# A change to a kernel

A Trainium2 kernel in raw Bass. Each change is traced through the code before it is run; then its result is given, and at the end why.

## The inputs

From the reference program:

~~~python
D_MODEL = 1024
BATCH = 1
SEQ = 512
DEPTH = 1
HEAD_DIM = 64
NSA_HEADS = 8
NSA_KV_HEADS = 2
NSA_GROUP = NSA_HEADS // NSA_KV_HEADS
SB_HEADS = 8
CMP_LEN = 32
CMP_STRIDE = 16
CMP_HIDDEN = 256
SEL_LEN = 64
SEL_TOPK = 4
WINDOW = 512
Q_BLOCK = 128
N_BUCKETS = 32
MAX_DISTANCE = 128
D_FF = 4 * D_MODEL
EPS = 1e-6
NEG = -1e30
FORCE_BONUS = 1e4
NSA_Q_W = NSA_HEADS * HEAD_DIM
NSA_KV_W = NSA_KV_HEADS * HEAD_DIM
SB_W = SB_HEADS * HEAD_DIM
SPLITS = (NSA_Q_W, 6 * NSA_KV_W, 3 * NSA_HEADS, 3 * SB_W, 2 * D_MODEL)
IN_COLS = sum(SPLITS)
kernel_name = 'hybrid_nsa_stickbreaking_block'
_drawn_inputs = setup_inputs
def setup_inputs(seed: int = 0) -> dict:
    key = jax.random.key(seed)
    ks = jax.random.split(key, 20)
    def nrm(k, shape, scale):
        return jax.random.normal(k, shape, jnp.float32) * scale
    flat_in = CMP_LEN * HEAD_DIM
    return {
        'x': nrm(ks[0], (BATCH, SEQ, D_MODEL), 1.0),
        'norm_attn': 1.0 + nrm(ks[1], (DEPTH, D_MODEL), 0.1),
        'w_in': nrm(ks[2], (DEPTH, D_MODEL, IN_COLS), D_MODEL ** -0.5),
        'rel_bias': nrm(ks[3], (N_BUCKETS, NSA_HEADS), 0.5),
        'cmp_k_pe': nrm(ks[4], (DEPTH, CMP_LEN, HEAD_DIM), 0.1),
        'cmp_k_w1': nrm(ks[5], (DEPTH, flat_in, CMP_HIDDEN), flat_in ** -0.5),
        'cmp_k_b1': nrm(ks[6], (DEPTH, CMP_HIDDEN), 0.02),
        'cmp_k_w2': nrm(ks[7], (DEPTH, CMP_HIDDEN, HEAD_DIM), CMP_HIDDEN ** -0.5),
        'cmp_v_pe': nrm(ks[8], (DEPTH, CMP_LEN, HEAD_DIM), 0.1),
        'cmp_v_w1': nrm(ks[9], (DEPTH, flat_in, CMP_HIDDEN), flat_in ** -0.5),
        'cmp_v_b1': nrm(ks[10], (DEPTH, CMP_HIDDEN), 0.02),
        'cmp_v_w2': nrm(ks[11], (DEPTH, CMP_HIDDEN, HEAD_DIM), CMP_HIDDEN ** -0.5),
        'w_up_nsa': nrm(ks[12], (DEPTH, NSA_Q_W, D_MODEL), NSA_Q_W ** -0.5),
        'w_up_sb': nrm(ks[13], (DEPTH, SB_W, D_MODEL), SB_W ** -0.5),
        'w_out': nrm(ks[14], (DEPTH, D_MODEL, D_MODEL), D_MODEL ** -0.5),
        'norm_mlp': 1.0 + nrm(ks[15], (DEPTH, D_MODEL), 0.1),
        'w_ff1': nrm(ks[16], (DEPTH, D_MODEL, D_FF), D_MODEL ** -0.5),
        'w_ff2': nrm(ks[17], (DEPTH, D_FF, D_MODEL), D_FF ** -0.5),
        'norm_final': 1.0 + nrm(ks[18], (D_MODEL,), 0.1),
    }
def setup_inputs(seed=0):
    import zlib
    import numpy as np
    out = dict(_drawn_inputs(seed))
    spreads = {}
    factors = {'cmp_k_pe': 24.838, 'cmp_k_b1': 64.0, 'cmp_v_pe': 3.828, 'cmp_v_b1': 8.0}
    for name, (base, spread) in spreads.items():
        noise = np.random.default_rng([zlib.crc32(name.encode()), seed]).standard_normal(out[name].shape)
        drawn = base * np.exp(spread * noise) if base else spread * noise
        out[name] = __import__('jax').numpy.asarray(drawn.astype(out[name].dtype))
    for name, factor in factors.items():
        out[name] = (out[name] * factor).astype(out[name].dtype)
    return out
~~~

## The kernel

This version passes the check below. Parts that the changes do not touch are left out, as marked.

~~~python
import math
from contextlib import ExitStack
import numpy as np
import concourse.bass as bass
from concourse import mybir
F32 = mybir.dt.float32
F32R = mybir.dt.float32r
BF16 = mybir.dt.bfloat16
U32 = mybir.dt.uint32
ALU = mybir.AluOpType
ACT = mybir.ActivationFunctionType
AX = mybir.AxisListType
P = 128
T = 512
D = 1024
KT = D // P
RT = T // P
DH = 64
H = 8
G = 2
HG = H // G
PAIRS = 4
CL, CS = 32, 16
NC = (T - CL) // CS + 1
CM = 256
CI = CL * DH // P
NB = T // 64
TOPK = 4
BUCKETS = 32
FT = 4 * D // P
QF = 4
EPS = 1e-6
ALL = slice(0, P)
GROUP = [slice(0, DH), slice(DH, P)]
HALF = [slice(0, T // 2), slice(T // 2, T)]
BIG = 1e30
FORCE = 1e4
P_CK, P_CV, P_V, P_KS, P_KW, P_QN = 0, 1, 2, 4, 5, 6
P_SV, P_SQK, P_GM = 10, 14, 22
P_UP = P_GM + 16
P_OUT = P_UP + 8
P_FF = P_OUT + 8
FF_ORDER = [(1, 0), (1, 1), (2, 0), (1, 2), (2, 1), (1, 3), (2, 2), (2, 3)]
NPANEL = P_FF + 8 * len(FF_ORDER)
RING = 4
GM_IN_ATT = 12
GM_SB = 4
UNITS = PAIRS * 2 * G * RT
SB_BEFORE = [24, 8] + [12] * 6
SB_BEHIND = [12, 4] + [0] * 6
NS_AHEAD = 8
NS_LAST = 9
NS_PRODUCTS = [0, 0, 24 - NS_AHEAD] + [2, 4, 3, 4, 4, 4, 3, 4] * 7 + [2, 4, 3, 4, 4] + [8, 6, 4, 0, 0]
def gate_steps():
    steps, made = {}, NS_AHEAD
    for i, n in enumerate(NS_PRODUCTS):
        made += n
        while len(steps) < made // 24:
            steps[len(steps)] = i + 1
    return {i: [GM_SB + 1 + j for j in steps if steps[j] == i] for i in steps.values()}
CMP_TRANSPOSE = [0, 2, 5, 7]
# ... lines 62 to 96 left out
USE = bank_plan()
GATE_STEPS = gate_steps()
# ... lines 99 to 112 left out
def later_use(name, i):
    b, use = USE[name]
    bi, per_i = USE[name[:-1] + (name[-1] + RING,)]
    assert b == bi
    return [b, use + (per_i - use) * i]
def ff_use(stage, n, q, i):
    b, use = USE[("ff", stage, n)]
    bq, per_q = USE[("ff", stage + 2, n)]
    bi, per_i = USE[("ff", stage, n + RING)]
    assert b == bq == bi
    return [b, use + (per_q - use) * q + (per_i - use) * i]
def unit(u):
    run, r = divmod(u, RT)
    p, bg = divmod(run, 2 * G)
    return p, bg // G, bg % G, r, run
def block_kernel(nc, xT, panels, w_gn, norms, rel_bias, pe, w1, b1, w2, onehot, cst, outT):
    with ExitStack() as ctx:
        top = [nc.sbuf_base + (-nc.sbuf_base) % 64]
        fence = ctx.enter_context(nc.sbuf_tensor("arena", [P, (nc.sbuf_usable_end - top[0] - 256) // 4], F32))
        limit = nc.sbuf_usable_end
        def place(name, shape, dt=F32, at=None):
            size = int(np.prod(shape[1:])) * (2 if dt == BF16 else 4)
            size += (-size) % 64
            start = top[0] if at is None else at
            if at is None:
                top[0] += size
            assert start + size <= limit, (name, start + size - limit)
            return nc.alloc_sbuf_tensor_at(name, shape, dt, offset=start)
        def sem(name):
            return ctx.enter_context(nc.semaphore(name))
# ... lines 143 to 167 left out
        nv = place("nv", [P, RT, 2, P])
        at_g = top[0]
        hank = place("hank", [P, PAIRS, G, T])
        at_gm = top[0]
        gm = place("gm", [P, GM_IN_ATT, T])
        small = top[0]
        ident = place("ident", [P, P])
        tables = place("tables", [P, 2 * NB + 1 + NB])
# ... lines 176 to 178 left out
        negtri = place("negtri", [P, P], F32R)
        negones = place("negones", [P, P], F32R)
        ident_r = place("ident_r", [P, P], F32R)
        diag_r = place("diag_r", [P, P], F32R)
# ... lines 183 to 191 left out
        rec = place("rec", [P, 4])
        at_pct = top[0]
        pct = place("pct", [P, G, T])
        at_odd = top[0]
        sq_lo = [sq_l, place("sq_l_odd", [P, PAIRS, T], F32R)]
        ckv = place("ckv", [P, 2, T], at=at_pct)
        xs = place("xs", [P, KT, T], at=at_gm)
        x2 = [place(f"x2{i}", [P, G, T], at=at_gm + 4096 * i) for i in range(2)]
        bm = [place(f"bm{i}", [P, CI, G * 32], at=at_gm + 8192 + 4096 * i) for i in range(2)]
        oneh = place("oneh", [BUCKETS + 1, 2 * T], at=at_gm + 16384)
        vec = place("vec", [H, 2 * T], at=at_gm + 20480)
        hid = place("hid", [P, CM], at=at_gm + 21504)
        hidTk = place("hidTk", [P, 2, G, 32], at=at_gm + 18432)
        hidTv = place("hidTv", [P, 2, G, 4, 32], at=at_gm + 18944)
        kc32 = place("kc32", [P, G, 32], at=at_gm + 20992)
        dmat = place("dmat", [P, H, 56], at=at_gm + 22528)
        c_t = place("c_t", [P, H, NC], at=at_gm + 8192)
        c_p = place("c_p", [P, 2, H, 32], at=at_gm + 9216)
        c_g = place("c_g", [P, 2, H, 32], at=at_gm + 11264)
        c_m = place("c_m", [P, 4, H], at=at_gm + 13312)
        c_s = place("c_s", [P, G, 40], at=at_gm + 13440)
        c_i = place("c_i", [P, G, NB], at=at_gm + 13760)
        c_8 = place("c_8", [P, G, NB], at=at_gm + 13824)
        c_x = place("c_x", [P, G, NB], U32, at=at_gm + 13888)
        c_f = place("c_f", [P, G, NB], at=at_gm + 13952)
        c_e = place("c_e", [P, G, NB, TOPK], at=at_gm + 14016)
        c_k = place("c_k", [P, G, NB], at=at_gm + 14272)
        w1s = [place("w1k", [P, CI, CM], at=at_g), place("w1v", [P, CI, CM], at=at_sbk)]
        sqt = place("sqt", [P, 2, T], at=at_sbq)
        sqs = place("sqs", [P, T], at=at_sbq + 4096)
        dts = place("dts", [55, H, P], at=at_sbq + 6144)
        relx = place("relx", [BUCKETS + 1, H], at=at_sbq + 10240)
        pes = place("pes", [P, 2, CI], at=at_sbq + 10304)
        b1s = place("b1s", [P, CM], at=at_sbq + 10496)
        w2k = place("w2k", [P, 2, 2, DH], at=at_sbq + 12544)
        w2v = place("w2v", [P, 2, DH], at=at_sbq + 13568)
        cstb = place("cstb", [P, 2 * P + 2 * T], at=at_sbv)
        gns = place("gns", [P, KT, 3 * H], at=at_sbv + 5632)
        VW = 2 * P + 3 * H
        vw_h = place("vw_h", [P, KT, VW], F32R, at=at_q)
        vw_l = place("vw_l", [P, KT, VW], F32R, at=at_q + 4 * KT * VW)
        kd1 = place("kd1", [P, 2, T], F32R, at=tmp_at)
        sq_odd[1] = place("sq_odd1", [P, T], F32R, at=tmp_at)
        KOFF = [0, T, 2 * T, T + 3 * P]
        KLEN = [T - P * k for k in range(RT)]
        SBW = 2 * T + 2 * P
        behind_gm = at_gm + 2048 * GM_SB
        at_ew = [at_g, at_g + 5120, at_g + 10240, behind_gm + 5120]
        ew = [place(f"ew{i}", [P, SBW], at=at_ew[i]) for i in range(4)]
        sp_h = [place(f"sp_h{i}", [P, SBW], F32R, at=behind_gm + 10240 * (1 - i)) for i in range(2)]
        sp_l = [place(f"sp_l{i}", [P, SBW], F32R, at=at_ew[i]) for i in range(4)]
        ns = [place(f"ns{i}", [P, T], at=at_odd + 2048 * i) for i in range(4)]
        ptp = [place(f"pt{i}", [P, RT + 1, T], at=at_sbk + 10240 * i) for i in range(2)]
        def probs(run, k):
            if run % 2 == 0:
                return ptp[run // 2 % 2][:, k, P * k:T]
            return ptp[run // 2 % 2][:, RT - k, 0:T - P * k]
        def probs_tile(run, r):
            t = ptp[run // 2 % 2]
            if run % 2 == 0:
                return t[:, 0:r + 1, P * r:P * r + P]
            last = t[:, RT, P * r:P * r + P]
            return bass.AP(last.tensor, last.offset, [list(last.ap[0]), [-(T + P), r + 1], [1, P]])
        gm2 = place("gm2", [P, 16 - GM_IN_ATT, T], at=at_g)
        mx = [place(f"mx{i}", [P, T], at=at_sbk + 16384 + 2048 * i) for i in range(4)]
        x_res = place("x_res", [P, KT, T], at=at_sbk)
        h2h = place("h2h", [P, KT, T], F32R, at=at_q)
        h2l = place("h2l", [P, KT, T], F32R, at=at_q + 16384)
        r_h = place("r_h", [P, 2 * 8, T], F32R, at=at_sbv)
        r_l = place("r_l", [P, 2 * 8, T], F32R, at=at_sbv + 32768)
        fin_sq = place("fin_sq", [P, 2, T], at=after_kept)
        fin_ss = place("fin_ss", [P, T], at=after_kept + 4096)
        bank = [ctx.enter_context(nc.psum_tensor(f"bank{i}", [P, T], F32)) for i in range(8)]
        full = [sem(f"bank{i}_full") for i in range(8)]
        free = [sem(f"bank{i}_free") for i in range(8)]
        def where(name):
            return name if isinstance(name, list) else USE[name]
        def claim(eng, name):
            b, n = where(name)
            if not (isinstance(n, int) and n == 0):
                eng.wait_ge(free[b], n)
            return bank[b]
        def filled(ins, name):
            ins.then_inc(full[where(name)[0]], 1)
        def result(eng, name):
            b, n = where(name)
            eng.wait_ge(full[b], n + 1)
            return bank[b]
        def emptied(ins, name):
            ins.then_inc(free[where(name)[0]], 1)
        def stored(eng, name):
            b, n = where(name)
            eng.wait_ge(free[b], n + 1)
# ... lines 285 to 298 left out
        q_twice, k_twice = sem("stick_queries_twice"), sem("keys_twice")
        zc, ze, zl, zs = sem("z_clamped"), sem("z_exp"), sem("z_log"), sem("softplus")
        zh, zlo, c_acc = sem("softplus_hi"), sem("softplus_lo"), sem("stick_sums")
        o_hi = sem("mixer_out_hi")
        s_exp, s_rec, s_nrm, s_pv = sem("scores_exp"), sem("sum_reciprocal"), sem("probs_ready"), sem("sparse_pv")
# ... lines 304 to 307 left out
        vf = nc.dram_tensor("bias_by_distance", [H, 2 * T], F32, kind="Internal").ap()
        def gate_tile(i):
            return gm[:, i, :] if i < GM_IN_ATT else gm2[:, i - GM_IN_ATT, :]
        SB_A = [(0, 0, T), (1, T, 2 * T), (2, 2 * T, SBW)]
        def stick_pv_done(eng, h):
            result(eng, ("osb", h // 2))
        def sparse_pv_done(eng, run):
            p, br = divmod(run // 2, 2)
            if br:
                result(eng, ("ons", p))
            else:
                eng.wait_ge(s_pv, p + 1)
        def token_pairs(eng, i):
            stored(eng, ("pan", i))
            for g in range(G):
                src = ckv[64 * g:64 * g + 64, i, :]
                eng.dma_start(x2[i][0:64, g, :], src).then_inc(x2_in[i], 16)
                eng.dma_start(x2[i][64:128, g, 0:T - 1], src[:, 1:T]).then_inc(x2_in[i], 16)
        block = ctx.enter_context(nc.Block())
        @block.sync
        def _(sp):
            def panel(p, i=0):
                if p >= RING:
                    sp.wait_ge(w_used, p - RING + 1 + RING * i)
                sp.dma_start(wraw[p % RING][:], panels[p + RING * i].rearrange("p (k m) -> p k m", k=8)).then_inc(w_in[p % RING], 16)
            def panel_loop(first, last):
                rounds = (last - first) // RING
                with sp.Fori(0, rounds) as i:
                    for j in range(RING):
                        panel(first + j, i)
                for p in range(first + RING * rounds, last):
                    panel(p)
# ... lines 340 to 363 left out
            for q in range(PAIRS):
                stick_pv_done(sp, H - 1 if q >= 2 else H - 3)
                sp.dma_start(hank[:, q], bass.AP(vf.tensor, 3 * P + 2 * T * q, [[1, P], [HG * 2 * T, G], [1, T]])).then_inc(hank_in[q], 16)
            panel_loop(P_GM + GM_SB + 4, P_UP + RING)
            sparse_pv_done(sp, 4 * PAIRS - 1)
# ... lines 369 to 378 left out
        def _(pool):
            def low(p, i=0):
                s = p % RING
                pool.wait_ge(w_hi, p + 1 + RING * i)
                nc.gpsimd.tensor_tensor(wlo[:, s], wraw[s][:], whi[:, s].bitcast(F32), ALU.subtract).then_inc(w_lo, 1)
            for got, done, half in ((first_hi, first_lo, slice(0, 4)), (w_hi, w_lo, slice(4, 8))):
                pool.wait_ge(got, 1)
                nc.gpsimd.tensor_tensor(wlo[:, 0, half], wraw[0][:, half], whi[:, 0, half].bitcast(F32), ALU.subtract).then_inc(done, 1)
            low(1)
            for c in range(2):
                pool.wait_ge(w_hi, P_V + c + 1)
                nc.gpsimd.tensor_tensor(vw_l[:, :, P * c:P * c + P], wraw[P_V + c][:], vw_h[:, :, P * c:P * c + P].bitcast(F32), ALU.subtract).then_inc(w_lo, 1)
            low(4)
            rounds = (NPANEL - 1) // RING
# ... lines 393 to 398 left out
        def _(act):
            A = nc.scalar.activation
            def exp_and_ln():
                nc.scalar.preload_act_table_set("natural_log_exp_and_others")
# ... lines 403 to 406 left out
            def split(p):
                s = p % RING
                act.wait_ge(w_in[s], 16 * (p // RING + 1))
                if p >= RING:
                    result(act, panel_product(p - RING))
                A(whi[:, s], wraw[s][:], ACT.Copy).then_inc(w_hi, 1)
            def split_half(p, half):
                s = p % RING
                if half == 0:
                    act.wait_ge(w_in[s], 16 * (p // RING + 1))
                    result(act, panel_product(p - RING))
                ins = A(whi[:, s, 4 * half:4 * half + 4], wraw[s][:, 4 * half:4 * half + 4], ACT.Copy)
                if half == 1:
                    ins.then_inc(w_hi, 1)
            def split_next(stage, n, q, i):
                p = P_FF + 8 * stage + n + RING
                s = p % RING
                act.wait_ge(w_in[s], 16 * (p // RING + 1) + 16 * (4 * q + i))
                result(act, ff_use(stage, n, q, i))
                A(whi[:, s], wraw[s][:], ACT.Copy).then_inc(w_hi, 1)
            for k in range(KT):
                if k < 2:
                    act.wait_ge([first_in, w_in[0]][k], 16)
                    A(whi[:, 0, 4 * k:4 * k + 4], wraw[0][:, 4 * k:4 * k + 4], ACT.Copy).then_inc([first_hi, w_hi][k], 1)
                if k == 0:
                    act.wait_ge(small_in, 16)
                act.wait_ge(x_in[k], 16)
                A(hh[:, k], xs[:, k], ACT.Copy, scale=nrm[:, 0, k:k + 1]).then_inc(h_hi, 1)
            split(1)
            for c in range(2):
                act.wait_ge(w_in[P_V + c], 16)
                A(vw_h[:, :, P * c:P * c + P], wraw[P_V + c][:], ACT.Copy).then_inc(w_hi, 1)
            act.wait_ge(gn_in, 16)
            A(vw_h[:, :, 2 * P:VW], gns[:], ACT.Copy).then_inc(gn_split, 1)
            for k in range(KT):
                if k >= 2:
# ... lines 443 to 455 left out
            act.wait_ge(vec_out, 16)
            act.dma_start(dts[:], bass.AP(vf.tensor, 0, [[16, 55], [2 * T, H], [1, P]])).then_inc(dt_in, 16)
            nt = [0]
            def round_tmp(p, *parts):
                act.wait_ge(t_in, nt[0] + 1)
                b = bank[USE[("pan", p)][0]]
                for a, dst in parts:
                    ins = A(dst, b[a, :], ACT.Copy)
                ins.then_inc(t_hi, 1)
                nt[0] += 1
            def cmp_exp(r):
                act.wait_ge(c_sub, r + 1)
                A(c_p[:, r % 2, :, 0:NC], c_t[:], ACT.Exp, scale=-1.0).then_inc(c_exp, 1)
# ... lines 469 to 473 left out
            split(8)
            round_tmp(P_KW, (ALL, kn_h[:, 0]))
            split(9)
            stored(act, "hid")
            A(hid[:], hid[:], ACT.Gelu_apprx_tanh).then_inc(hid_act, 1)
            for j in range(PAIRS):
                round_tmp(P_QN + j, *((GROUP[g], qn[g][GROUP[g], j]) for g in range(G)))
                split(P_QN + j + RING)
            exp_and_ln()
            act.wait_ge(kc_cp, 1)
            A(kc[:, :, 0], kc32[:], ACT.Copy).then_inc(kc_split, 1)
            split(14)
            split(15)
            cmp_exp(0)
            split(16)
            split(17)
            cmp_exp(1)
            def queries_twice(p):
                for o in range(2):
                    A(sq_odd[p % 2][GROUP[o]], sq_h[GROUP[1], p], ACT.Copy).then_inc(q_twice, 1)
                act.wait_ge(q_twice, 3 * p + 2)
                A(sq_h[GROUP[1], p], sq_h[GROUP[0], p], ACT.Copy).then_inc(q_twice, 1)
            for i in range(8):
                p, qk = divmod(i, 2)
                if qk:
                    round_tmp(P_SQK + i, *((GROUP[o], sk[o][GROUP[o], p]) for o in range(2)))
                else:
                    round_tmp(P_SQK + i, (ALL, sq_h[:, p]))
                if i == 3:
                    stored(act, ("pan", P_SQK))
                    queries_twice(0)
                if i in (1, 3):
                    cmp_exp(2 + i // 2)
                split(P_SQK + i + RING)
            def stick_weights(h):
                act.wait_ge(c_acc, h + 1)
                act.wait_ge(zlo, 3 * h + 3)
                for i, lo, hi in SB_A:
                    emptied(A(ew[h % 4][:, lo:hi], bank[3 * (h % 2) + i][:, 0:hi - lo], ACT.Exp), ("z", h, i))
            def stick_out_high(p):
                A(sq_h[:, p], result(act, ("osb", p))[:], ACT.Copy).then_inc(o_hi, 1)
            for h in range(H):
                w = ew[h % 4]
                if h % 2 == 1 and h >= 3:
                    stick_out_high((h - 3) // 2)
                for i, lo, hi in SB_A:
                    act.wait_ge(zc, 3 * h + i + 1)
                    A(w[:, lo:hi], w[:, lo:hi], ACT.Exp).then_inc(ze, 1)
                for i, lo, hi in SB_A:
                    act.wait_ge(ze, 3 * h + i + 1)
                    A(w[:, lo:hi], w[:, lo:hi], ACT.Ln, bias=onec[:], scale=1.0).then_inc(zl, 1)
                if h:
                    stick_weights(h - 1)
                for i, lo, hi in SB_A:
                    act.wait_ge(zs, 3 * h + i + 1)
                    A(sp_h[h % 2][:, lo:hi], w[:, lo:hi], ACT.Copy).then_inc(zh, 1)
                if h % 2 == 0 and h // 2 + 1 < PAIRS:
                    stored(act, ("pan", P_SQK + 7))
                    queries_twice(h // 2 + 1)
                if h == H - 1:
                    for g in range(G):
                        A(kd1[GROUP[g]], kn_h[GROUP[1]], ACT.Copy).then_inc(k_twice, 1)
                    act.wait_ge(k_twice, 2)
                    A(kn_h[GROUP[1]], kn_h[GROUP[0]], ACT.Copy).then_inc(k_twice, 1)
                if h % 2 == 1:
                    split(P_GM + h // 2 + RING)
            stick_weights(H - 1)
            for i in range(UNITS + 5):
                if i == 2:
                    stick_out_high(PAIRS - 1)
                if i < UNITS:
                    n = P * (unit(i)[3] + 1)
                    stored(act, ("s", i))
                    if i >= 4:
                        act.wait_ge(s_rec, i - 3)
                    A(ns[i % 4][:, 0:n], ns[i % 4][:, 0:n], ACT.Exp, scale=-1.0, bias=nmin[:, i % 4:i % 4 + 1],
                      accum_out=rsum[:, i % 4:i % 4 + 1]).then_inc(s_exp, 1)
                if i >= 5 and i % 6 in (5, 1) and i < UNITS:
                    split_half(P_GM + GM_SB + RING + (i - 5) // 6, i % 6 % 5)
                u = i - 3
                if 0 <= u < UNITS:
                    r, run = unit(u)[3:]
                    ps = result(act, ("t", u))
                    if run >= 4 and run % 2 == 0 and r == 0:
                        sparse_pv_done(act, run - 4)
                    emptied(A(probs_tile(run, r),
                              ps[:, 0:P * (r + 1)].rearrange("p (k t) -> p k t", k=r + 1), ACT.Copy), ("t", u))
                if i >= 16 and i % 16 == 4:
                    p = i // 16 - 1
                    A(qn[0][:, p], result(act, ("ons", p))[:], ACT.Copy).then_inc(o_hi, 1)
            for i in range(16):
                j = i // 2 + 8 * (i % 2)
                if i in (2, 6):
# ... lines 567 to 570 left out
            for n in range(KT):
                act.wait_ge(mxs, n + 1)
                A(hh[:, n], mx[2 * (n % 2)][:], ACT.Copy).then_inc(m_hi, 1)
                split(P_UP + n + RING)
            for n in range(KT):
                stored(act, ("out", n))
                A(h2h[:, n], x_res[:, n], ACT.Copy, scale=nrm[:, 1, n:n + 1]).then_inc(h2hi, 1)
                if n >= 2:
                    act.wait_ge(x_ss, n - 1)
# ... lines 580 to 585 left out
            def hidden_high(n, nr, row):
                act.wait_ge(r_sc, nr + 1)
                A(r_h[:, row], tmp[:, n % 2], ACT.Copy).then_inc(r_hi, 1)
            for n in range(8):
                split(P_FF + n + RING)
# ... lines 591 to 621 left out
        def _(dve):
            V = nc.vector
# ... lines 624 to 631 left out
            for k in range(KT):
                dve.wait_ge(h_hi, k + 1)
                V.scalar_tensor_tensor(out=hl[:, k], in0=xs[:, k], scalar=nrm[:, 0, k:k + 1], in1=hh[:, k].bitcast(F32),
                                       op0=ALU.mult, op1=ALU.subtract).then_inc(h_lo, 1)
            dve.wait_ge(gn_split, 1)
            V.tensor_tensor(vw_l[:, :, 2 * P:VW], gns[:], vw_h[:, :, 2 * P:VW].bitcast(F32), ALU.subtract).then_inc(gn_split, 1)
            for k in range(KT):
                dve.wait_ge(sq_done, k + 1)
                if k == 0:
                    V.tensor_copy(sqs[:], sqt[:, 0]).then_inc(sqs_done, 1)
                else:
                    dve.wait_ge(sqs_done, k)
                    V.tensor_tensor(sqs[:], sqs[:], sqt[:, k % 2], ALU.add).then_inc(sqs_done, 1)
            def bias_half(i):
                ps = result(dve, f"vec{i}")
                emptied(V.tensor_copy(vec[:, T * i:T * i + T], ps[0:H, :]), f"vec{i}")
# ... lines 648 to 657 left out
            def values(name, i, dst, width):
                ps = result(dve, name)
                for a in range(2):
                    r = 2 * i + a
                    ins = V.tensor_scalar(dst[r], ps[:, width * a:width * a + width], rcol[:, r:r + 1], None, ALU.mult)
                emptied(ins, name)
# ... lines 664 to 670 left out
            for i in range(2):
                dve.wait_ge(x2_in[i], 16 * 4)
                for g in range(G):
# ... lines 674 to 676 left out
                    V.tensor_tensor(bm[i][:, :, 32 * g:32 * g + NC], view,
                                    pes[:, i, :].unsqueeze(2).to_broadcast([P, CI, NC]), ALU.add).then_inc(bm_done, 1)
            dve.wait_ge(gate_st, 1)
            V.tensor_scalar(gate[:], gate[:], 1.0, None, ALU.add).then_inc(gate_st, 1)
            dve.wait_ge(gate_st, 2)
            V.reciprocal(gate[:], gate[:]).then_inc(gate_st, 1)
# ... lines 683 to 685 left out
            def evac(name, scale, *parts):
                i = nt[0]
                nt[0] += 1
                ps = result(dve, name)
                V.scalar_tensor_tensor(out=ps[:], in0=ps[:], scalar=scale, in1=rstd_b[:],
                                       op0=ALU.mult, op1=ALU.mult).then_inc(t_in, 1)
                dve.wait_ge(t_in, i + 1)
                dve.wait_ge(t_hi, i + 1)
                for a, lo, hi in parts:
                    ins = V.tensor_tensor(lo, ps[a, :], hi.bitcast(F32), ALU.subtract)
                emptied(ins, name)
            def evac_queries(j):
                evac(("pan", P_QN + j), -DH ** -0.5, *((GROUP[g], qn[g][GROUP[1 - g], j], qn[g][GROUP[g], j]) for g in range(G)))
# ... lines 699 to 711 left out
            V.tensor_copy(negtri[:], cstb[:, 0:P]).then_inc(cast_done, 1)
            V.tensor_scalar(negones[:], ident[:], 0.0, -1.0, ALU.mult, ALU.add).then_inc(cast_done, 1)
            V.tensor_copy(diag_r[:], cstb[:, P:2 * P]).then_inc(cast_done, 1)
            V.tensor_copy(ident_r[:], ident[:]).then_inc(cast_done, 1)
# ... lines 716 to 722 left out
            dve.wait_ge(kc_split, 1)
            V.tensor_tensor(kc[:, :, 1], kc32[:], kc[:, :, 0].bitcast(F32), ALU.subtract).then_inc(kc_split, 1)
            def cmp_scores(r):
                dview = dmat[:, :, 30 + 8 * r - NC + 1:30 + 8 * r + 1][:, :, ::-1]
                if r:
                    dve.wait_ge(c_exp, r)
                ps = result(dve, ("cs", r))[:].rearrange("p (h a c) -> p h a c", h=H, a=2)
                V.tensor_tensor(c_t[:], ps[:, :, 0, 0:NC], dview, ALU.add).then_inc(c_bias, 1)
                dve.wait_ge(c_bias, r + 1)
                emptied(V.tensor_tensor(c_t[:], ps[:, :, 1, 0:NC], c_t[:], ALU.add), ("cs", r))
                stored(dve, ("cs", r))
                V.tensor_reduce(c_m[:, 0, :], c_t[:], AX.X, ALU.min).then_inc(c_min, 1)
                dve.wait_ge(c_min, r + 1)
                V.tensor_tensor(c_t[:], c_t[:], c_m[:, 0, :].unsqueeze(2).to_broadcast([P, H, NC]), ALU.subtract).then_inc(c_sub, 1)
            sel = [0]
            def step(ins):
                sel[0] += 1
                ins.then_inc(c_link, 1)
                dve.wait_ge(c_link, sel[0])
            def cmp_probs(r):
# ... lines 743 to 752 left out
                if r < 2:
                    return
                step(V.tensor_reduce(c_s[:, :, 1:1 + NC], pr.rearrange("p (g j) c -> p g c j", g=G)[:, :, 0:NC, :], AX.X, ALU.add))
                row = c_s[:].ap[0]
                win = bass.AP(c_s[:].tensor, c_s[:].offset, [list(row), [40, G], [4, NB], [1, 5]])
                step(V.tensor_reduce(c_i[:], win, AX.X, ALU.add))
                step(V.tensor_tensor(c_i[:], c_i[:], scoreadd[:, r - 2, :].unsqueeze(1).to_broadcast([P, G, NB]), ALU.add))
                for g in range(G):
                    step(V.max(c_8[:, g, :], c_i[:, g, :]))
# ... lines 762 to 767 left out
                step(V.tensor_reduce(c_k[:], c_e[:], AX.X, ALU.max))
                V.tensor_scalar(c_k[:], c_k[:], -BIG, BIG, ALU.mult, ALU.add).then_inc(c_pready, 1)
            def ct_read(r):
                ps = result(dve, ("ct", r))
                ins = V.tensor_copy(pct[:, :, P * r:P * r + P], ps[:, 0:2 * P].rearrange("p (g t) -> p g t", g=G))
                if r >= 2:
                    ins = V.tensor_copy(maskT[0:2 * NB, r - 2, :], ps[0:2 * NB, 2 * P:3 * P])
                emptied(ins, ("ct", r))
# ... lines 776 to 778 left out
            def sb_values(i):
                values(("sv", i), i % 2, [sv[:, r, 2 * P * (i // 2):2 * P * (i // 2) + 2 * P] for r in range(RT)], 2 * P)
# ... lines 781 to 787 left out
            for i in range(8):
                p, qk = divmod(i, 2)
                if qk:
                    evac(("pan", P_SQK + i), 1.0, *((GROUP[o], sk[o][GROUP[1 - o], p], sk[o][GROUP[o], p]) for o in range(2)))
                else:
                    evac(("pan", P_SQK + i), DH ** -0.5, *((GROUP[o], sq_lo[o][GROUP[o], p], sq_h[GROUP[o], p]) for o in range(2)))
                if i == 1:
                    cmp_probs(1)
                    cmp_scores(2)
                if i == 3:
                    cmp_probs(2)
                    cmp_scores(3)
                if i == 5:
                    ct_read(2)
                    cmp_probs(3)
            def gate_logit(i):
                if i == GM_SB:
                    dve.wait_ge(c_acc, H)
                emptied(V.tensor_tensor(gate_tile(i), result(dve, ("gm", i))[:], rstd_b[:], ALU.mult), ("gm", i))
            def o_low(name, hi, lo, n):
                ps = result(dve, name)
                dve.wait_ge(o_hi, n + 1)
                emptied(V.tensor_tensor(lo, ps[:], hi.bitcast(F32), ALU.subtract), name)
            for h in range(H):
                w, b = ew[h % 4], 3 * (h % 2)
                if h >= 4:
                    stick_pv_done(dve, h - 4)
                for i, lo, hi in SB_A:
                    result(dve, ("z", h, i))
                    V.tensor_scalar(w[:, lo:hi], bank[b + i][:, 0:hi - lo], 40.0, None, ALU.min).then_inc(zc, 1)
                if h % 2 == 1 and h >= 3:
                    o_low(("osb", (h - 3) // 2), sq_h[:, (h - 3) // 2], sq_l[:, (h - 3) // 2], (h - 3) // 2)
                if h == 0:
                    ct_read(3)
                if h % 2 == 0:
                    gate_logit(h // 2)
                for i, lo, hi in SB_A:
                    dve.wait_ge(zl, 3 * h + i + 1)
                    V.tensor_tensor(w[:, lo:hi], bank[b + i][:, 0:hi - lo], w[:, lo:hi], ALU.max).then_inc(zs, 1)
                for i, lo, hi in SB_A:
                    dve.wait_ge(zh, 3 * h + i + 1)
                    V.tensor_tensor(sp_l[h % 4][:, lo:hi], w[:, lo:hi], sp_h[h % 2][:, lo:hi].bitcast(F32), ALU.subtract).then_inc(zlo, 1)
            gate_logit(GM_SB)
            for i in range(UNITS + 5):
                if i == 2:
                    o_low(("osb", PAIRS - 1), sq_h[:, PAIRS - 1], sq_l[:, PAIRS - 1], PAIRS - 1)
                if i < UNITS:
                    p, br, g, r, run = unit(i)
                    n = P * (r + 1)
                    ps = result(dve, ("s", i))
                    if i % (UNITS // PAIRS) == 0:
                        dve.wait_ge(hank_in[p], 16)
                    if i >= 4:
                        result(dve, ("t", i - 4))
                    emptied(V.tensor_tensor_reduce(ns[i % 4][:, 0:n], ps[:, 0:n], hank[:, p, g, 0:n][:, ::-1], 1.0, 3.0e38,
                                                   ALU.add, ALU.min, nmin[:, i % 4:i % 4 + 1]), ("s", i))
                u = i - 1
                if 0 <= u < UNITS:
                    p, br, g, r, run = unit(u)
                    n = P * (r + 1)
                    dve.wait_ge(s_exp, u + 1)
                    V.reciprocal(rec[:, u % 4:u % 4 + 1], rsum[:, u % 4:u % 4 + 1]).then_inc(s_rec, 1)
                    dve.wait_ge(s_rec, u + 1)
                    V.tensor_scalar(ns[u % 4][:, 0:n], ns[u % 4][:, 0:n], rec[:, u % 4:u % 4 + 1],
                                    gate[:, r, g * HG + p, 2 - br:3 - br], ALU.mult, ALU.mult).then_inc(s_nrm, 1)
                for j in GATE_STEPS.get(i, ()):
                    gate_logit(j)
                if i >= 16 and i % 16 == 4:
                    p = i // 16 - 1
                    o_low(("ons", p), qn[0][:, p], qn[1][:, p], PAIRS + p)
            gate_logit(15)
            for n in range(KT):
                a, b = mx[2 * (n % 2)], mx[2 * (n % 2) + 1]
                dve.wait_ge(sig_done, 2 * n + 2)
                if n >= 2:
                    dve.wait_ge(m_lo, n - 1)
                for i, t in ((0, a), (1, b)):
                    ps = result(dve, (f"up{i}", n))
                    ins = V.tensor_tensor(t[:], ps[:], gate_tile(n + 8 * i), ALU.mult)
                    emptied(ins, (f"up{i}", n))
                stored(dve, ("up0", n))
                stored(dve, ("up1", n))
                V.tensor_tensor(a[:], a[:], b[:], ALU.add).then_inc(mxs, 1)
                dve.wait_ge(m_hi, n + 1)
                V.tensor_tensor(hl[:, n], a[:], hh[:, n].bitcast(F32), ALU.subtract).then_inc(m_lo, 1)
            dve.wait_ge(xres_in, 16 * RING)
            def add_sq(n, sq, acc, got, done):
                dve.wait_ge(got, n + 1)
                if n == 0:
                    V.tensor_copy(acc, sq).then_inc(done, 1)
                else:
                    dve.wait_ge(done, n)
                    V.tensor_tensor(acc, acc, sq, ALU.add).then_inc(done, 1)
            for n in range(KT):
                ps = result(dve, ("out", n))
                ins = V.tensor_tensor(x_res[:, n], ps[:], x_res[:, n], ALU.add)
                emptied(ins, ("out", n))
                dve.wait_ge(h2hi, n + 1)
                V.scalar_tensor_tensor(out=h2l[:, n], in0=x_res[:, n], scalar=nrm[:, 1, n:n + 1], in1=h2h[:, n].bitcast(F32),
                                       op0=ALU.mult, op1=ALU.subtract).then_inc(h2lo, 1)
                add_sq(n, tmp[:, n % 2], mx[0][:], x_sq, x_ss)
            dve.wait_ge(rs2, 1)
            def hidden_tile(name, n, nr, row, peeled=False):
                t = tmp[:, n % 2]
                ps = result(dve, name)
                if not (peeled and n < 2):
                    dve.wait_ge(r_lo, nr - 1)
                V.tensor_scalar(t, ps[:], 0.0, None, ALU.max).then_inc(r_pos, 1)
                dve.wait_ge(r_pos, nr + 1)
                emptied(V.tensor_tensor(t, ps[:], t, ALU.mult), name)
                stored(dve, name)
                V.tensor_tensor(t, t, rstd_b[:], ALU.mult).then_inc(r_sc, 1)
                dve.wait_ge(r_hi, nr + 1)
                V.tensor_tensor(r_l[:, row], t, r_h[:, row].bitcast(F32), ALU.subtract).then_inc(r_lo, 1)
            def add_product(name, n):
                ps = result(dve, name)
                emptied(V.tensor_tensor(x_res[:, n], ps[:], x_res[:, n], ALU.add), name)
            for n in range(8):
                hidden_tile(("ff", 0, n), n, n, n, peeled=True)
# ... lines 907 to 916 left out
            def final_norm(t):
                c = HALF[t]
                dve.wait_ge(rs3, t + 1)
                for n in range(KT):
                    V.scalar_tensor_tensor(out=x_res[:, n, c], in0=x_res[:, n, c], scalar=nrm[:, 2, n:n + 1], in1=tmp[:, 0, c],
                                           op0=ALU.mult, op1=ALU.mult).then_inc(y_fin, 1)
# ... lines 923 to 932 left out
        def _(pe_):
            M = nc.tensor.matmul
            def three(out, lh, ll, rh, rl, start, stop, **kw):
                M(out, ll, rh, start=start, stop=False, **kw)
                M(out, lh, rl, start=False, stop=False, **kw)
                return M(out, lh, rh, start=False, stop=stop, **kw)
            def panel(p, name, xh, xl, first=0, last=24, ready=None, more=0, row=0, cols=slice(0, T), tilewise=False):
                s = p % RING
                b = bank[where(name)[0]]
# ... lines 942 to 1014 left out
            def bias_rows(i):
                pe_.wait_ge(table_in, 16 * 3)
                b = claim(pe_, f"vec{i}")
                filled(M(b[0:H, :], relx[:], oneh[:, T * i:T * i + T], start=True, stop=True), f"vec{i}")
# ... lines 1019 to 1051 left out
            for m in range(2):
                ins = nc.tensor.transpose(b[:, P * m:P * m + P], hid[:, P * m:P * m + P], ident[:])
            filled(ins, "hidT")
            panel(8, ("pan", 8), hh, hl)
# ... lines 1056 to 1067 left out
            def cmp_scores(r):
                pe_.wait_ge(kc_split, 2)
                stored(pe_, ("pan", P_QN + 3))
                b = claim(pe_, ("cs", r))
                for h in range(H):
                    g, j = divmod(h, HG)
                    ins = M(b[:, 64 * h:64 * h + 64], qn[g][:, j, P * r:P * r + P], kc[:, g].rearrange("p a c -> p (a c)"),
                            start=True, stop=True)
                filled(ins, ("cs", r))
            def cmp_transpose(r):
                b = claim(pe_, ("ct", r))
                pe_.wait_ge(c_pready, [1, 2, 4, 6][r])
                for g in range(G):
                    ins = nc.tensor.transpose(b[:, P * g:P * g + P], c_g[:, r % 2, HG * g:HG * g + HG, :].rearrange("p j c -> p (j c)"), ident[:])
                if r >= 2:
                    ins = nc.tensor.transpose(b[0:2 * NB, 2 * P:3 * P], c_k[:].rearrange("p g n -> p (g n)"), ident[:])
                filled(ins, ("ct", r))
            value_panels(P_SV, [("sv", 0), ("sv", 1)])
            cmp_scores(0)
            value_panels(P_SV + 2, [("sv", 2), ("sv", 3)])
            cmp_scores(1)
            for i in range(8):
                panel(P_SQK + i, ("pan", P_SQK + i), hh, hl)
                if i in CMP_TRANSPOSE[:3]:
                    cmp_transpose(CMP_TRANSPOSE.index(i))
                if i in (1, 3):
                    cmp_scores(2 + i // 2)
            def gate_products(first, count):
                while count:
                    i, m = divmod(first, 24)
                    n = min(count, 24 - m)
                    panel(P_GM + i, ("gm", i), hh, hl, m, m + n)
                    first, count = first + n, count - n
            def logits(h):
                p, odd = divmod(h, 2)
                keys = sk[odd]
                queries = sq_odd[p % 2][:] if odd else sq_h[:, p]
                b = 3 * odd
                for i in range(3):
                    claim(pe_, ("z", h, i))
                stored(pe_, ("pan", P_SQK + 2 * p + 1))
                pe_.wait_ge(q_twice, 3 * p + 3)
                for k in (0, 1, 3, 2):
                    o = bank[b + KOFF[k] // T][:, KOFF[k] % T:KOFF[k] % T + KLEN[k]]
                    kk = slice(P * k, P * k + P)
                    M(o, keys[:, p, kk], queries[:, P * k:T], start=(k != 3), stop=False, skip_group_check=True)
                    M(o, keys[:, p, kk], sq_lo[odd][:, p, P * k:T], start=False, stop=False, skip_group_check=True)
                    ins = M(o[:, 0:P], ident_r[:], diag_r[:], start=False, stop=False, skip_group_check=True)
                    if k != 1:
                        filled(ins, ("z", h, KOFF[k] // T))
            def stick_sums(h):
                b = 3 * (h % 2)
                pe_.wait_ge(zlo, 3 * h + 3)
                for k in range(RT):
                    for j in range(k, RT):
                        c = KOFF[k] % T + P * (j - k)
                        o = bank[b + KOFF[k] // T][:, c:c + KLEN[j]]
                        w = negtri if j == k else negones
                        for part in (sp_l[h % 4], sp_h[h % 2]):
                            ins = M(o, w[:], part[:, KOFF[j]:KOFF[j] + KLEN[j]], start=False, stop=False, skip_group_check=True)
                ins.then_inc(c_acc, 1)
            def stick_pv(p):
                for i in range(3):
                    stored(pe_, ("z", 2 * p, i))
                    stored(pe_, ("z", 2 * p + 1, i))
                o = claim(pe_, ("osb", p))
                for k in range(RT):
                    for half in range(2):
                        h = 2 * p + half
                        ins = M(o[64 * half:64 * half + 64, P * k:T], sv[:, k, DH * h:DH * h + DH],
                                ew[h % 4][:, KOFF[k]:KOFF[k] + KLEN[k]], start=(k == 0), stop=(k == RT - 1), skip_group_check=True)
                filled(ins, ("osb", p))
            pe_.wait_ge(cast_done, 5)
            pe_.wait_ge(zero_done, 5)
            stored(pe_, ("sv", 2))
            stored(pe_, ("sv", 3))
            logits(0)
            gate_done = 0
            for h in range(H):
                gate_products(gate_done, SB_BEFORE[h])
                gate_done += SB_BEFORE[h]
                if h == 0:
                    cmp_transpose(3)
                if h + 1 < H:
                    logits(h + 1)
                if h and h % 2 == 0:
                    stick_pv(h // 2 - 1)
                gate_products(gate_done, SB_BEHIND[h])
                gate_done += SB_BEHIND[h]
                stick_sums(h)
            def scores(u):
                p, br, g, r, run = unit(u)
                n = P * (r + 1)
                b = bank[USE[("s", u)][0]]
                claim(pe_, ("s", u))
                masked = br == 1 and r >= 2
                M(b[:, 0:n], qn[g][:, p, P * r:P * r + P], (kn_h, kd1)[g][:, br, 0:n], start=True, stop=False)
                ins = M(b[:, 0:n], qn[g][:, p, P * r:P * r + P], kn_l[g][:, br, 0:n], start=False, stop=not masked)
                if masked:
                    stored(pe_, ("ct", r))
                    ins = M(b[:, 0:n], maskT[:, r - 2, :], blk_r[:, g, 0:n], start=False, stop=True)
                filled(ins, ("s", u))
            pe_.wait_ge(k_twice, 3)
# ... lines 1171 to 1175 left out
            def turn(u):
                p, br, g, r, run = unit(u)
                b = bank[USE[("t", u)][0]]
                claim(pe_, ("t", u))
                pe_.wait_ge(s_nrm, u + 1)
                for k in range(r + 1):
                    ins = nc.tensor.transpose(b[:, P * k:P * k + P], ns[u % 4][:, P * k:P * k + P], ident[:])
                filled(ins, ("t", u))
            def sparse_pv(pair):
                p, br = divmod(pair, 2)
                o = bank[USE[("ons", p)][0]]
                if br == 0:
                    claim(pe_, ("ons", p))
                    stored(pe_, ("ct", RT - 2))
                    stored(pe_, ("ct", RT - 1))
                    for g in range(G):
                        a = slice(32 * p, 32 * p + 32)
                        M(o[64 * g:64 * g + 64, :], vc[a, g, :], pct[a, g, :], start=True, stop=False, skip_group_check=True)
                stored(pe_, ("t", 2 * RT * pair + 2 * RT - 2))
                stored(pe_, ("t", 2 * RT * pair + 2 * RT - 1))
                for k in range(RT):
                    for g in range(G):
                        ins = M(o[64 * g:64 * g + 64, P * k:T], nv[:, k, 1 - br, 64 * g:64 * g + 64], probs(2 * pair + g, k),
                                start=False, stop=(k == RT - 1), skip_group_check=True)
                if br:
                    filled(ins, ("ons", p))
# ... lines 1202 to 1263 left out
            def total(t):
                b = claim(pe_, ("rms3", t))
                pe_.wait_ge(y_ss, 8 + 4 * t)
                filled(M(b[:, HALF[t]], ones[:], fin_ss[:, HALF[t]], start=True, stop=True), ("rms3", t))
# ... lines 1268 to 1273 left out
def bucket(n):
    exact = BUCKETS // 2
    if n < exact:
        return n
    return min(BUCKETS - 1, exact + int(math.log(n / exact) / math.log(128 / exact) * (BUCKETS - exact)))
# ... lines 1279 to 1297 left out
        add = np.where((n == own[:, None]) | (n == 0), FORCE, np.where(n <= own[:, None], 0.0, -FORCE))
# ... lines 1299 to 1302 left out
def kernel(**inputs):
# ... lines 1304 to 1309 left out
    def cols(m):
        n = m.shape[1] // P
        return m.reshape(KT, P, n, P).transpose(2, 1, 0, 3).reshape(n, P, KT * P)
    def kvc(i):
        return w_in[:, kv + P * i:kv + P * i + P]
# ... lines 1315 to 1342 left out
    args = [nc.dram_tensor(k, v.shape, mybir.dt.from_np(v.dtype), kind="ExternalInput").ap() for k, v in arrays.items()]
    args.append(nc.dram_tensor("out_0_dram", (P, KT, T), F32, kind="ExternalOutput").ap())
# ... lines 1345 to 1349 left out
~~~

## The check

Each version is built for the chip and then run in the instruction-level simulator with its race detector on. The run must end, and the outputs must be finite and agree with the reference within bounds. A version can fail by a data race, a semaphore race, a deadlock, NaN or inf, wrong values, a read of memory that it has not written, or a refusal by the build. The simulator fills memory that was never written with NaN and refuses most reads of bytes that still belong to an earlier tile. The race detector takes semaphore waits and drains, with what follows from them, as order. Queue order serves between TensorE's matmuls and transposes, except in the row-tile case below; on another engine it does not order a compute instruction's write after an earlier compute instruction's read, whatever the distance. It also counts as data races, when nothing orders them, two engines on one PSUM bank and 32-partition quadrant, reads included; two matmuls from different row tiles of one tiling mode into one bank and quadrant; and two Pool instructions in which different Q7 cores both read or both write the same 16 partitions, the cores being counted from each operand's start partition. A wait on an engine's compute instruction covers its earlier compute instructions. Most reads of SBUF or PSUM bytes last written under another tensor's name are refused, padding included.

## Change 1, to the kernel above

~~~diff
--- before.py
+++ after.py
@@ -238,8 +238,16 @@
         behind_gm = at_gm + 2048 * GM_SB
         at_ew = [at_g, at_g + 5120, at_g + 10240, behind_gm + 5120]
         ew = [place(f"ew{i}", [P, SBW], at=at_ew[i]) for i in range(4)]
-        sp_h = [place(f"sp_h{i}", [P, SBW], F32R, at=behind_gm + 10240 * (1 - i)) for i in range(2)]
-        sp_l = [place(f"sp_l{i}", [P, SBW], F32R, at=at_ew[i]) for i in range(4)]
+        at_sx_h, at_sx_l = top[0], at_gm + 23552
+        top[0] += 1024
+        sx = [place(f"sx{i}", [P, P], at=at_sx_l + 512 * i) for i in range(2)]
+        def with_suffix(name, at, at_sx):
+            n = (at_sx - at) // 4
+            t = place(name, [P, n + P], F32R, at=at)
+            first = t[:, 2 * T:2 * T + P]
+            return t, t[:, n:n + P], bass.AP(first.tensor, first.offset, [list(first.ap[0]), [n - 2 * T, 2], [1, P]])
+        sp_h, sx_h, tail_h = zip(*[with_suffix(f"sp_h{i}", behind_gm + 10240 * (1 - i), at_sx_h + 512 * i) for i in range(2)])
+        sp_l, sx_l, tail_l = zip(*[with_suffix(f"sp_l{i}", at_ew[i], at_sx_l + 512 * (i % 2)) for i in range(4)])
         ns = [place(f"ns{i}", [P, T], at=at_odd + 2048 * i) for i in range(4)]
         ptp = [place(f"pt{i}", [P, RT + 1, T], at=at_sbk + 10240 * i) for i in range(2)]
         def probs(run, k):
@@ -507,7 +515,7 @@
                 split(P_SQK + i + RING)
             def stick_weights(h):
                 act.wait_ge(c_acc, h + 1)
-                act.wait_ge(zlo, 3 * h + 3)
+                act.wait_ge(zlo, 4 * h + 4)
                 for i, lo, hi in SB_A:
                     emptied(A(ew[h % 4][:, lo:hi], bank[3 * (h % 2) + i][:, 0:hi - lo], ACT.Exp), ("z", h, i))
             def stick_out_high(p):
@@ -525,8 +533,10 @@
                 if h:
                     stick_weights(h - 1)
                 for i, lo, hi in SB_A:
-                    act.wait_ge(zs, 3 * h + i + 1)
+                    act.wait_ge(zs, 4 * h + i + 1)
                     A(sp_h[h % 2][:, lo:hi], w[:, lo:hi], ACT.Copy).then_inc(zh, 1)
+                act.wait_ge(zs, 4 * h + 4)
+                A(sx_h[h % 2], sx[h % 2][:], ACT.Copy).then_inc(zh, 1)
                 if h % 2 == 0 and h // 2 + 1 < PAIRS:
                     stored(act, ("pan", P_SQK + 7))
                     queries_twice(h // 2 + 1)
@@ -824,9 +834,15 @@
                 for i, lo, hi in SB_A:
                     dve.wait_ge(zl, 3 * h + i + 1)
                     V.tensor_tensor(w[:, lo:hi], bank[b + i][:, 0:hi - lo], w[:, lo:hi], ALU.max).then_inc(zs, 1)
+                dve.wait_ge(zs, 4 * h + 3)
+                V.tensor_tensor(sx[h % 2][:], w[:, 2 * T + P:SBW], w[:, T + 3 * P:2 * T], ALU.add).then_inc(zs, 1)
                 for i, lo, hi in SB_A:
-                    dve.wait_ge(zh, 3 * h + i + 1)
+                    if i == 1:
+                        dve.wait_ge(zs, 4 * h + 4)
+                    dve.wait_ge(zh, 4 * h + i + 1)
                     V.tensor_tensor(sp_l[h % 4][:, lo:hi], w[:, lo:hi], sp_h[h % 2][:, lo:hi].bitcast(F32), ALU.subtract).then_inc(zlo, 1)
+                dve.wait_ge(zh, 4 * h + 4)
+                V.tensor_tensor(sx_l[h % 4], sx[h % 2][:], sx_h[h % 2].bitcast(F32), ALU.subtract).then_inc(zlo, 1)
             gate_logit(GM_SB)
             for i in range(UNITS + 5):
                 if i == 2:
@@ -1117,14 +1133,19 @@
                         filled(ins, ("z", h, KOFF[k] // T))
             def stick_sums(h):
                 b = 3 * (h % 2)
-                pe_.wait_ge(zlo, 3 * h + 3)
+                pe_.wait_ge(zlo, 4 * h + 4)
                 for k in range(RT):
-                    for j in range(k, RT):
+                    for j in range(k, 2 if k < 2 else RT):
                         c = KOFF[k] % T + P * (j - k)
                         o = bank[b + KOFF[k] // T][:, c:c + KLEN[j]]
                         w = negtri if j == k else negones
                         for part in (sp_l[h % 4], sp_h[h % 2]):
                             ins = M(o, w[:], part[:, KOFF[j]:KOFF[j] + KLEN[j]], start=False, stop=False, skip_group_check=True)
+                    if k < 2:
+                        c = KOFF[k] % T + P * (2 - k)
+                        o = bank[b + KOFF[k] // T][:, c:c + 2 * P]
+                        for part in (tail_l[h % 4], tail_h[h % 2]):
+                            M(o, negones[:], part, start=False, stop=False, skip_group_check=True)
                 ins.then_inc(c_acc, 1)
             def stick_pv(p):
                 for i in range(3):
~~~

### Trace

1. Hunks in order.
   - Placement: `sp_h` and `sp_l` become longer tensors with a 128-column suffix. `sx[0..1]` is F32 at `at_gm + 23552 + 512*i`. `sx_h` sits at the old `top[0]`, which grows by 1024 bytes. `tail_h` and `tail_l` are two-block patterns.
   - ACT `stick_weights`: the `zlo` target becomes `4*h+4`.
   - ACT head loop: `zs` targets become `4*h+i+1`, and a fourth copy `sx` → `sx_h` increments `zh`.
   - DVE head loop: an add into `sx` (`zs`), renumbered `zh` waits, an extra `zs` wait at `i == 1`, and a subtract into `sx_l` (`zlo`).
   - PE `stick_sums`: `zlo` target `4*h+4`. For k < 2, the j = 2 and j = 3 products are replaced by two products over `tail_*`.

2. Is the sum the same? `KOFF` = [0, 512, 1024, 896], `KLEN` = [512, 384, 256, 128], `SBW` = 1280. Key tile 2 holds query tiles 2 and 3 at 1024:1152 and 1152:1280. Key tile 3 holds query tile 3 at 896:1024. `w[:, 2 * T + P:SBW]` is 1152:1280 and `w[:, T + 3 * P:2 * T]` is 896:1024, so `sx` is keys 2+3 at query tile 3. The tail is columns 1024:1152 followed by the suffix.
   - k=0: j runs 0,1, then c = 256 and the output is 256:512 of bank b. Before, j=2 wrote 256:512 and j=3 wrote 384:512.
   - k=1: j=1, then c = 0+128 and the output is 128:384 of bank b+1. Before, these were 128:384 and 256:384.
   - k=2: j=2,3 as before. k=3: j=3 only.

   Both removed products used `negones`, so adding before multiplying is equal up to rounding. Masked entries give max(z, 0) = 0 after the Ln, so the add brings in nothing there. The high/low split of the fp32 sum matches the one used elsewhere.

3. Does `c_acc` still mark the end? `ins` is reassigned only in the j loop; its last value is k=3, j=3, the `sp_h` part. That is the last matmul issued. The Trainium skill's page on TensorE states that matmuls start and complete in program order, so the increment covers the tail products as well.

4. The tail pattern: the first element is column 1024, the step is `n - 2T`, the count is 2, and the inner run is 128. For `sp_l0`, n = (16384+23552)/4 = 9984 and the step is 8960. `sp_l1` gives 8832+... ; with its own start, n = (39936+512-5120)/4 = 8832 and the step is 7808. Both are far below the 32768-element step limit. Dim 0 is copied from the slice, so partitions come from dim 0 alone. The last column read is n+127, inside the n+128 columns. Element counts are 256 on both sides, though the output slice is written with one free dimension and the moving operand with two. The stream order of the 256 elements agrees. Whether `matmul` compares the number of dimensions is not shown, so that remains a small doubt.

5. Bytes. `sp_h0` runs at_gm+18432..23552, `sp_h1` 8192..13312, `ew3` 13312..18432, and `ew0..2` end at at_g+15360, below at_gm = at_g+16384. `sx0` is 23552..24064 and `sx1` 24064..24576, exactly the tail of `gm` tile 11 (22528..24576). No live head buffer is touched. Earlier tenants are `dmat` (22528..24320) and `vec` (20480..24576).
   - Is `dmat` still needed? Its last reader is DVE `cmp_scores(3)` at i=3 of the `P_SQK` loop. That add increments `c_bias` and is followed by `dve.wait_ge(c_bias, r + 1)`, so the read has finished before any `sx` write.
   - `vec` was read by the DMA that ACT awaits with `act.wait_ge(vec_out, 16)`. The `dts` load and the `dmat` data follow from that, so DVE's later write is behind it.
   - Tile 11 of `gm` is written after `gate_logit(4)`, which waits `c_acc >= 8`. All suffix reads by PE are complete then.

6. `sx_h` lies above everything allocated before it. The later `place` calls printed all use `at=`, so nothing shifts. Room for 1024 more bytes depends on sizes in the left-out lines; the total cannot be formed. The same goes for whether late-phase buffers reach that region; they would be written long after head 7.

7. Counts. `zs`: three maxima and one add, 4 per head. The add waits `4*h+3`, which covers all three maxima. ACT's copies wait 4h+1..4h+3, then 4h+4 for `sx`. `zh`: 4 per head on ACT. DVE waits 4h+1..4h+3, then 4h+4. `zlo`: 4 per head, and PE and ACT wait 4h+4. For h=0 these end at 4, for h=3 at 16, for h=7 at 32. Each semaphore has a single incrementing engine, and no old `3*h` target remains on these three in the printed lines; `zc`, `ze` and `zl` still count 3.

8. Within one head, does `sp_l` overwrite `w` before `sx` has read it? At i=0 it writes 0:512, disjoint from 896:1024 and 1152:1280. At i=1 `dve.wait_ge(zs, 4 * h + 4)` comes first, and i=2 follows it. That is the wait DVE needs for a write after its own read.
   The last subtract reads `sx` and writes the same bytes as `sx_l`, at equal element addresses in one instruction. ACT's read of `sx` is ended by `zh >= 4h+4`. The same wait publishes `sx_h`.

9. Across heads: `sx[h%2]` at h=2 overwrites the suffix that PE read in `stick_sums(0)`. PE's queue is `stick_sums(0)`, then `logits(2)` in iteration 1. DVE at h=2 calls `result(dve, ("z", 2, i))`, whose increments are on matmuls after `stick_sums(0)`, so the wait covers them. At h=7, `logits(7)` is issued in iteration 6, after `stick_sums(5)`.
   `sx_h[h%2]` is rewritten by ACT after `zs >= 4h+4`, which follows that same DVE wait and also DVE's own read two heads back. PE reads `sx_h` behind `zlo >= 4h+4`, and DVE had waited `zh >= 4h+4` before that increment.

10. Names: `sx` bytes are written as `sx{h%2}`, read by ACT and DVE under that name, then rewritten as `sp_l{h%4}` and read by PE under that name. Index h%4 has parity h%2, so `512 * (i % 2)` lands on the same bytes. With h=2, `sp_l2` writes its own suffix before PE reads it. `sp_h{h%2}` is written in all four pieces each head. No stale name is read.

11. Cycle check: the ACT copy needs the DVE add, which needs only the maxima. The DVE subtract needs the ACT copy. ACT calls `stick_weights(h-1)` before its `zs` waits of head h, and it needs `stick_sums(h-1)`, whose `zlo` of 4h depends on ACT's work in head h-1 only. No engine waits for something behind itself.

12. Operands: the new DVE add and subtract are on 128 partitions, SBUF only, all starting at partition 0. The ACT copy writes F32R as its siblings do. GpSimd takes no part.

13. Weighing: no fault was met. The riskiest new access is the reuse of the shared `sx`/`sx_l` bytes two heads later, closed by `result(dve, ("z", h, i))` behind `stick_sums(h-2)`. What remains open is the unseen 1024-byte margin and the two-block moving operand against a flat output. The forecast is that the version passes.

Verdict before the run: it passes the check (chance of passing: 84 in 100).

### Result

The version passed the check. It also gave the right result on a Trainium2 chip.

## Why change 1 passed

A near version read memory that it had not written, or went out of bounds:

~~~text
RuntimeError: Attempt to read data for sbuf tensor tail_l0_152 (id: 110) accessed memory that's potentially conflicting with
  - sp_l0_140 (line 140, 
~~~

From that version to this one (the hunks that bear on the fault; one other is left out):

~~~diff
--- before.py
+++ after.py
@@ -239,17 +239,14 @@
         at_ew = [at_g, at_g + 5120, at_g + 10240, behind_gm + 5120]
         ew = [place(f"ew{i}", [P, SBW], at=at_ew[i]) for i in range(4)]
-        sp_h = [place(f"sp_h{i}", [P, SBW], F32R, at=behind_gm + 10240 * (1 - i)) for i in range(2)]
-        sp_l = [place(f"sp_l{i}", [P, SBW], F32R, at=at_ew[i]) for i in range(4)]
         at_sx_h, at_sx_l = top[0], at_gm + 23552
         top[0] += 1024
-        sx_h = [place(f"sx_h{i}", [P, P], F32R, at=at_sx_h + 512 * i) for i in range(2)]
         sx = [place(f"sx{i}", [P, P], at=at_sx_l + 512 * i) for i in range(2)]
-        sx_l = [place(f"sx_l{i}", [P, P], F32R, at=at_sx_l + 512 * i) for i in range(2)]
-        def suffix_view(name, at, at_sx):
+        def with_suffix(name, at, at_sx):
             n = (at_sx - at) // 4
-            t = place(name, [P, n + P], F32R, at=at)[:, 2 * T:2 * T + P]
-            return bass.AP(t.tensor, t.offset, [list(t.ap[0]), [n - 2 * T, 2], [1, P]])
-        tail_h = [suffix_view(f"tail_h{i}", behind_gm + 10240 * (1 - i), at_sx_h + 512 * i) for i in range(2)]
-        tail_l = [suffix_view(f"tail_l{i}", at_ew[i], at_sx_l + 512 * (i % 2)) for i in range(4)]
+            t = place(name, [P, n + P], F32R, at=at)
+            first = t[:, 2 * T:2 * T + P]
+            return t, t[:, n:n + P], bass.AP(first.tensor, first.offset, [list(first.ap[0]), [n - 2 * T, 2], [1, P]])
+        sp_h, sx_h, tail_h = zip(*[with_suffix(f"sp_h{i}", behind_gm + 10240 * (1 - i), at_sx_h + 512 * i) for i in range(2)])
+        sp_l, sx_l, tail_l = zip(*[with_suffix(f"sp_l{i}", at_ew[i], at_sx_l + 512 * (i % 2)) for i in range(4)])
         ns = [place(f"ns{i}", [P, T], at=at_odd + 2048 * i) for i in range(4)]
         ptp = [place(f"pt{i}", [P, RT + 1, T], at=at_sbk + 10240 * i) for i in range(2)]
@@ -846,5 +843,5 @@
                     V.tensor_tensor(sp_l[h % 4][:, lo:hi], w[:, lo:hi], sp_h[h % 2][:, lo:hi].bitcast(F32), ALU.subtract).then_inc(zlo, 1)
                 dve.wait_ge(zh, 4 * h + 4)
-                V.tensor_tensor(sx_l[h % 2][:], sx[h % 2][:], sx_h[h % 2][:].bitcast(F32), ALU.subtract).then_inc(zlo, 1)
+                V.tensor_tensor(sx_l[h % 4], sx[h % 2][:], sx_h[h % 2].bitcast(F32), ALU.subtract).then_inc(zlo, 1)
             gate_logit(GM_SB)
             for i in range(UNITS + 5):
~~~

The easiest place to break was the PE read of `tail_l[h % 4]` and `tail_h[h % 2]`. One operand takes columns 1024:1152 of a main buffer and 128 columns lying far beyond it, and those bytes are written by separate instructions.

The deciding rule comes from the check and the message: most reads of SBUF or PSUM bytes last written under another tensor's name are refused. In `with_suffix`, one `place(name, [P, n + P], F32R, at=at)` yields the main tensor, the suffix `t[:, n:n + P]` and the tail pattern built on `first.tensor`. The writes to `sp_l[h % 4][:, lo:hi]` and `sx_l[h % 4]` and the tail read therefore all carry the name `sp_l{i}`.

The near version placed each tail as its own tensor through `suffix_view`, over bytes written as `sp_l` and `sx_l`, or as `sp_h` and `sx_h`. Its message names exactly `tail_l0_152` against `sp_l0_140`. The suffix write changed from `sx_l[h % 2]` to `sx_l[h % 4]` for the same reason: `sx_l[2]` and `sx_l[0]` share bytes but belong to different tensors.

Order holds too. `dve.wait_ge(zs, 4 * h + 4)` stands before the `i == 1` overwrite of `w`, and the `("z", h, i)` waits on DVE come after `stick_sums(h - 2)`. The near version's chip result is not run.

The trace in hindsight. The forecast was right. Step 10 decided it: `sx` bytes are rewritten as `sp_l{h%4}` and read by PE under that name, which is the point where the near version failed. Steps 8 and 9 closed the overwrite within a head and the reuse two heads later. The pass settles the doubt of step 4 over a two-block moving operand against a flat output, and the doubt of step 6 over 1024 more bytes. Step 6 rested on left-out lines, and step 4 worked out the step for `sp_l0` and `sp_l1` only (8960 and 7808), not for `sp_l2` and `sp_l3`, nor for `sp_h`, whose suffix start cannot be formed from the printed lines.

To carry over. When one access pattern is made to span two separately written regions, check that the last write of each of those bytes before the read, and the read, go through the same named tensor, including the index parity where several names share the suffix bytes.
